# A change to a kernel

A Trainium2 kernel in raw Bass. Each change is traced through the code before it is run; then its result is given, and at the end why.

## The inputs

From the reference program:

~~~python
D_MODEL = 1024
BATCH = 1
SEQ = 512
DEPTH = 1
DEC_BATCH = 8
DEC_SEQ = 16
PAST_LEN = 1024
CHUNK = 64
GLA_BLOCK = 16
EPS = 1e-6
SSD_HEADS = 16
SSD_HEAD_DIM = 64
SSD_INNER = SSD_HEADS * SSD_HEAD_DIM
SSD_GROUPS = 2
SSD_STATE = 128
SSD_CONV = 4
SSD_CONV_DIM = SSD_INNER + 2 * SSD_GROUPS * SSD_STATE
GLA_HEADS = 4
GLA_DK = 128
GLA_DV = 256
GLA_RANK = 16
GLA_TAU = 16.0
ML_HEADS = 4
ML_DK = 256
ML_DV = 256
ML_INNER = ML_HEADS * ML_DV
FFN_HIDDEN = -(-8 * D_MODEL // (3 * 256)) * 256
IN_SPLITS = (SSD_INNER, SSD_CONV_DIM, SSD_HEADS,
             GLA_HEADS * GLA_DK, GLA_HEADS * GLA_DK, GLA_HEADS * GLA_DV,
             GLA_HEADS * GLA_DV, GLA_RANK,
             ML_HEADS * ML_DK, ML_HEADS * ML_DK, ML_INNER,
             ML_HEADS, ML_HEADS, ML_INNER,
             3 * D_MODEL)
IN_DIM = sum(IN_SPLITS)
kernel_name = 'gated_parallel_ssd_gla_mlstm_stream_step'
~~~

The reference program's inputs, by name, type and shape:

~~~text
x_prompt: float32 [1, 512, 1024]
x_sample: float32 [8, 16, 1024]
c_prompt: float32 [1, 1024]
c_sample: float32 [8, 1024]
state_ssd_conv: float32 [1, 8, 3, 1536]
state_ssd: float32 [1, 8, 16, 64, 128]
state_gla: float32 [1, 8, 4, 128, 256]
state_mlstm_c: float32 [1, 8, 4, 256, 256]
state_mlstm_n: float32 [1, 8, 4, 256]
state_mlstm_m: float32 [1, 8, 4]
w_ada: float32 [1, 1024, 6144]
b_ada: float32 [1, 6144]
g_pre_mix: float32 [1, 1024]
g_post_mix: float32 [1, 1024]
g_pre_ffn: float32 [1, 1024]
g_post_ffn: float32 [1, 1024]
w_in: float32 [1, 1024, 12840]
ssd_conv_w: float32 [1, 4, 1536]
ssd_conv_b: float32 [1, 1536]
ssd_dt_bias: float32 [1, 16]
ssd_a_log: float32 [1, 16]
ssd_d: float32 [1, 16]
ssd_norm: float32 [1, 1024]
gla_w_gate: float32 [1, 16, 512]
gla_b_gate: float32 [1, 512]
gla_norm: float32 [1, 1024]
ml_b_i: float32 [1, 4]
ml_b_f: float32 [1, 4]
ml_b_o: float32 [1, 1024]
ml_norm: float32 [1, 1024]
b_branch: float32 [1, 3072]
w_br_ssd: float32 [1, 1024, 1024]
w_br_gla: float32 [1, 1024, 1024]
w_br_ml: float32 [1, 1024, 1024]
w_out: float32 [1, 1024, 1024]
w_ffn_gate: float32 [1, 1024, 2816]
w_ffn_up: float32 [1, 1024, 2816]
w_ffn_down: float32 [1, 2816, 1024]
~~~

## The kernel

This version passes the check below. Parts that the changes do not touch are left out, as marked.

~~~python
from contextlib import ExitStack
import numpy as np
import concourse.bass as bass
from concourse import mybir
F32 = mybir.dt.float32
F32R = mybir.dt.float32r
BF16 = mybir.dt.bfloat16
ALU = mybir.AluOpType
ACT = mybir.ActivationFunctionType
AX = mybir.AxisListType.X
P = 128
D = 1024
KT = D // P
SEQ, DEC_B, DEC_S = 512, 8, 16
T = SEQ + DEC_B * DEC_S
NT = T // P
NPT = SEQ // P
HALF = T // 2
NSTREAM = 1 + DEC_B
# ... lines 20 to 27 left out
CB = 512
# ... lines 29 to 78 left out
    def sem(self, name):
        if name not in self.sems:
            self.sems[name] = self.stack.enter_context(self.nc.semaphore(self.tag + name))
        return self.sems[name]
# ... lines 83 to 97 left out
def over(ap, axis, n):
    ap = ap.unsqueeze(axis)
    shape = list(ap.shape)
    shape[axis] = n
    return ap.to_broadcast(shape)
def rows_of(ap, n):
    return ap.partition_broadcast(n)
ADA_FIRST = 2 * D // CB
ADA_ALL = 6 * D // CB
QUADS = 4
QW = QUADS * CB
def ada_product(nc, acc, c_t, w, k):
    for j in range(QUADS):
        last = nc.tensor.matmul(acc[j * 32:(j + 1) * 32, :], c_t[:, k, :], w[:, j * CB:(j + 1) * CB],
                                start=(k == 0), stop=(k == KT - 1))
    return last
# ... lines 114 to 119 left out
        self.nc, self.stack, self.tag, self.all, self.shared, self.own = nc, stack, tag, sems, shared, {}
        self.single = single
    def sem(self, name):
        if self.shared is None or name in self.single:
            return self.all.sem(self.tag + name)
        if name not in self.own:
            self.own[name] = self.shared.take()
        return self.own[name]
# ... lines 128 to 137 left out
class Stage:
    PREV = ()
# ... lines 140 to 143 left out
    def end(self, eng):
        eng.drain().then_inc(self.m.sem("finished"), 1)
CW = 256
WINO_BANK = (0, 1, 4, 2, 3, 0, 3)
class Chunk:
    def __init__(self, kind, how, pieces, dst=0, units=None):
        self.kind, self.how, self.pieces, self.dst = kind, how, pieces, dst
        self.n_units = units or (4 if kind == "CM" else NT)
class Projection:
# ... lines 153 to 158 stand in the diff
        E = m.sem
        self.raw = m.sb("raw", [P, 2, KT, CW])
        self.hi = m.sb("hi", [P, 2, KT, CW], F32R)
        self.lo = m.sb("lo", [P, 2, KT, CW], F32R)
        self.acc = m.ps("acc", [P, 2, 512])
        self.tm_out = m.sb("tm_out", [P, self.RING, CW])
        self.cm_out = m.sb("cm_out", [P, self.RING, HALF])
# ... lines 166 to 171 stand in the diff
        self.tabulate()
    def how(self, u):
        return self.chunks[self.units[u][0]].how
    def tabulate(self):
        U, N = len(self.units), len(self.chunks)
        self.first, self.final = [None] * N, [None] * N
        self.ring, self.nth, self.bank, self.rank = [], [], [], []
        seen, tm, cm, used = {}, 0, 0, [0] * 8
        for u, (n, x) in enumerate(self.units):
# ... lines 181 to 183 left out
            self.nth.append(seen.get(how, 0))
            seen[how] = self.nth[-1] + 1
# ... lines 186 to 194 stand in the diff
        u_out = self.first[self.first_of("out")]
        self.blocks, self.free_at, held, at = {}, {}, [None] * 8, None
        for n, c in enumerate(self.chunks):
# ... lines 198 to 240 left out
        self.index = {job: k for k, job in enumerate([(0, 0), (0, 1)] + [job for sp in self.splits for job in sp])}
# ... lines 242 to 245 left out
    def buffers(self, n):
        s = self.slot[n]
        if s >= 2:
            c = slice((s - 2) * CW, (s - 1) * CW)
            own = self.merge.yt[0]
            return self.raw_x[:, s - 2], own[0][:, :, c], own[1][:, :, c]
        return self.raw[:, s], self.hi[:, s], self.lo[:, s]
    def load(self, sp, n):
        s = self.slot[n]
        before = [k for k in range(n) if self.slot[k] == s]
# ... lines 256 to 264 left out
    def split_hi(self, act, n, q):
        if self.chunks[n].how in ("wino", "down"):
            return self.block_hi(act, n, q)
        raw, hi, _ = self.buffers(n)
# ... lines 269 to 276 left out
        self.nc.scalar.activation(hi[:, k, 0:w], raw[:, k, 0:w], ACT.Copy).then_inc(self.hi_done, 1)
    def split_lo(self, dve, n, q):
        if self.chunks[n].how in ("wino", "down"):
            return self.block_lo(dve, n, q)
        raw, hi, lo = self.buffers(n)
        w, k = self.width(n), slice(4 * q, 4 * q + 4)
        dve.wait_ge(self.hi_done, self.index[n, q] + 1)
        self.nc.vector.tensor_tensor(lo[:, k, 0:w], raw[:, k, 0:w], hi[:, k, 0:w].bitcast(F32), ALU.subtract
                                     ).then_inc(self.lo_done, 1)
# ... lines 286 to 294 left out
        own = self.blocks[n, q]
        flat = part[:].rearrange("p s k c -> p (s k c)")[:, own[0] * 512:(own[-1] + 1) * 512]
        return flat if self.chunks[n].how == "down" else flat.rearrange("p (k c) -> p k c", k=4)
    def block_hi(self, act, n, q):
# ... lines 299 to 303 left out
        self.nc.scalar.activation(self.block(self.hi, n, q), self.block_source(n, q), ACT.Copy).then_inc(self.hi_done, 1)
    def block_lo(self, dve, n, q):
        if self.chunks[n].how == "wino":
            self.ffn.sum(dve, n, q)
        dve.wait_ge(self.hi_done, self.index[n, q] + 1)
        self.nc.vector.tensor_tensor(self.block(self.lo, n, q), self.block_source(n, q),
                                     self.block(self.hi, n, q).bitcast(F32), ALU.subtract).then_inc(self.lo_done, 1)
    def out(self, u):
        b = self.bank[u]
        return self.acc[:, b] if b < 2 else self.mx[:, b - 2]
    def unit_out(self, n, x):
        return self.out(self.first[n] + x)[:, 0:HALF]
    def multiply(self, pe, u):
# ... lines 317 to 319 left out
        hi, lo = self.buffers(n)[1:] if c.how not in ("wino", "down") else (None, None)
        if c.how == "wino":
            pe.wait_ge(self.lo_done, self.index[n, x] + 1)
        elif u == self.first[n]:
            pe.wait_ge(self.lo_done, self.index[n, self.last_job[n]] + 1)
        if self.rank[u]:
            pe.wait_ge(self.read[self.bank[u]], self.rank[u])
# ... lines 327 to 330 left out
        ahi, alo = self.acts(c)
# ... lines 332 to 335 left out
        elif c.how == "up":
            self.norm.ready(pe, x)
        if c.kind == "CM":
# ... lines 339 to 347 stand in the diff
        else:
            tok = slice(x * P, (x + 1) * P)
            out = self.out(u)[:, 0:CW]
            for k in range(KT):
                nc.tensor.matmul(out, ahi[:, k, tok], lo[:, k], start=(k == 0), stop=False)
# ... lines 353 to 360 left out
    def evicted(self, eng, u):
        eng.wait_ge(self.read[self.bank[u]], self.rank[u] + 1)
    def act_unit(self, act, u):
# ... lines 364 to 369 left out
            self.act_late(act, u - 1)
        if u >= 2:
# ... lines 372 to 378 stand in the diff
            self.ring_free(act, u)
            if c.how == "copy_cm":
                nc.scalar.activation(out, acc[:, 0:HALF], ACT.Copy).then_inc(read, 1)
# ... lines 382 to 385 left out
        elif c.how in ("copy_tm", "silu_tm"):
# ... lines 387 to 389 left out
            if c.how == "copy_tm":
                nc.scalar.activation(out, acc[:, 0:CW], ACT.Copy).then_inc(read, 1)
            else:
                nc.scalar.activation(out, acc[:, 0:CW], ACT.Tanh, scale=0.5).then_inc(self.tanh_done, 1)
# ... lines 394 to 408 left out
    def act_late(self, act, u):
        how = self.how(u)
        if how == "bias_tm":
            out = self.tm_out[:, self.ring[u] % self.RING, :]
            self.evicted(act, u)
            self.nc.scalar.activation(out, out, ACT.Tanh, scale=0.5).then_inc(self.biased, 1)
# ... lines 415 to 424 left out
        if c.how in self.CM:
# ... lines 426 to 430 left out
        elif c.how in self.TM:
# ... lines 432 to 436 left out
    def dve_unit(self, dve, u):
        nc = self.nc
        n, x = self.units[u]
# ... lines 440 to 446 stand in the diff
            nc.vector.scalar_tensor_tensor(out, out, 1.0, acc[:, 0:CW], ALU.add, ALU.mult).then_inc(read, 1)
        elif c.how == "bias_tm":
# ... lines 449 to 470 left out
        if u and c.how not in ("wino", "down", "merge"):
            self.dve_late(dve, u - 1)
    def dve_late(self, dve, u):
        how = self.how(u)
# ... lines 475 to 498 left out
    def take_early(self, act, u):
        n, x = self.units[u]
        act.wait_ge(self.acc_full, u + 1)
        self.conv.take(act, self.chunks[n].dst + x // 2, x % 2, self.out(u), self.read[self.bank[u]])
    def warm_load(self, sp, n):
        self.load(sp, n)
# ... lines 505 to 513 stand in the diff
        r = self.ring[u]
        eng.wait_ge(self.cm_stored[r % self.RING], 16 * (r // self.RING + 1))
# ... lines 516 to 522 stand in the diff
        self.hi, self.lo, self.c_t, self.table, self.masks, self.table_src = *acts, c_t, table, masks, table_src
        self.c_all, self.x_rows, self.b_ada, self.mods, self.negs = c_all, x_rows, b_ada, mods, negs
        self.w_k = w_ada[0].rearrange("(k p) n -> p k n", p=P)
        self.x, self.xt = x, xt
        self.w = m.sb("w", [P, KT, QW])
        self.c_rows, self.c_silu = m.sb("c_rows", [NSTREAM, D]), m.sb("c_silu", [NSTREAM, D])
        self.junk = m.sb("junk", [P, D])
        self.bias, self.rows = m.sb("bias", [P, CB]), m.sb("rows", [P, CB])
        self.stat = m.sb("stat", [P, NT, 3])
        self.power = m.sb("power", [P, 1])
    def over(self, eng):
# ... lines 534 to 539 stand in the diff
            sp.dma_start(self.c_rows[s:NSTREAM if s else 1, :], self.c_all[s]).then_inc(E("c_in"), 16)
# ... lines 541 to 553 stand in the diff
    def act_start(self, act):
        E, nc = self.m.sem, self.nc
        self.conv.load_rows(act)
        act.wait_ge(E("c_in"), 32)
        nc.scalar.activation(self.c_silu[:], self.c_rows[:], ACT.Silu).then_inc(E("silu"), 1)
        for t in range(NT + 1):
# ... lines 560 to 563 left out
            if t:
                for q in range(2):
                    act.wait_ge(E("tr"), 2 * (t - 1) + q + 1)
                    nc.scalar.activation(self.xt[:, 4 * q:4 * q + 4, (t - 1) * P:t * P],
                                         self.mx[:, 2 * ((t - 1) % 2) + q, :].rearrange("p (k c) -> p k c", k=4), ACT.Copy
# ... lines 569 to 586 stand in the diff
        nc.gpsimd.memset(self.power[:], -0.5)
        pool.drain()
        for t in range(NT):
            pool.wait_ge(E("squared"), t + 1)
# ... lines 591 to 596 stand in the diff
        nc.vector.memset(self.c_t[:], 0.0)
        dve.drain()
        dve.wait_ge(E("ct_tr"), 1)
        nc.vector.tensor_copy(self.c_t[:, :, 0:NSTREAM], self.ct_ps).then_inc(E("c_t"), 1)
        for t in range(NT):
            dve.wait_ge(E("rstd"), t + 1)
# ... lines 603 to 637 stand in the diff
        nc.vector.tensor_copy(self.masks[:, 0, :], self.ident)
        nc.vector.tensor_copy(self.masks[:, 1:, :], self.negs)
    @property
    def ct_ps(self):
        return self.proj.acc[:, 0, 0:KT * NSTREAM].rearrange("p (k s) -> p k s", k=KT)
    def pe_start(self, pe):
        E, nc = self.m.sem, self.nc
# ... lines 645 to 650 left out
        for t in range(NT):
            pe.wait_ge(E("xs"), t + 1)
            for q in range(2):
                if t >= 2:
                    pe.wait_ge(E("turned"), 2 * (t - 2) + q + 1)
                for k in range(4):
                    last = nc.tensor.transpose(self.mx[:, 2 * (t % 2) + q, k * P:(k + 1) * P],
                                               self.x[:, t, (4 * q + k) * P:(4 * q + k + 1) * P], self.ident)
                last.then_inc(E("tr"), 1)
# ... lines 660 to 682 stand in the diff
    NR = NH + 5
    STEPS = [("conv", c) for c in range(XBC // P + 2)]
    def __init__(self, nc, m, consts, mx, keep, br_rows, sources, outs, early_rows, keep_cols):
        self.nc, self.m, self.ident, self.mx = nc, m, consts("ident"), mx
        self.sources, self.outs, self.br_rows = sources, outs, br_rows
        self.x_tm, self.b_tm, self.bc_cm, self.br_bias, self.norm_cols, self.g_cols, self.pre_cols = keep
        NC, NH, NR = self.NC, self.NH, self.NR
        self.rows, self.bias_rows = early_rows[0:NR, 0:XBC], early_rows[0:8 * KT, XBC:XBC + P]
        self.cols = keep_cols
# ... lines 692 to 694 left out
        self.conv = m.sb("conv", [P, 2, T])
# ... lines 696 to 698 left out
        E = m.sem
        self.rows_in, self.cols_tr, self.cols_ready = E("rows_in"), E("cols_tr"), E("cols_ready")
        self.summed, self.silu_done, self.tok_tr, self.tok_read = E("summed"), E("silu_done"), E("tok_tr"), E("tok_read")
        self.tail_read, self.taken, self.out_stored = E("tail_read"), E("taken"), E("out_stored")
    def bank(self, c):
# ... lines 704 to 713 left out
    def pe_start(self, pe):
# ... lines 715 to 718 left out
        self.nc.tensor.transpose(self.mx[:, 5, 384:384 + 8 * KT], self.bias_rows, self.ident[0:8 * KT, 0:8 * KT]
                                 ).then_inc(self.cols_tr, 1)
# ... lines 721 to 723 left out
    def dve_cols(self, dve):
        nc = self.nc
        dve.wait_ge(self.cols_tr, 1)
# ... lines 727 to 730 left out
        nc.vector.tensor_copy(self.cols[:], self.mx[:, 5, 0:self.NC * self.NR].rearrange(
            "p (c r) -> p c r", c=self.NC)).then_inc(self.cols_ready, 1)
        dve.wait_ge(self.cols_ready, 1)
    def take(self, act, c, half, acc, read):
        nc, s = self.nc, c % 2
        if half == 0:
            if c >= 2:
                act.wait_ge(self.summed, c - 1)
            nc.scalar.activation(self.raw_p[:, s, HIST:HIST + HALF], acc[:, 0:HALF], ACT.Copy).then_inc(read, 1)
# ... lines 740 to 742 left out
        nc.scalar.activation(self.raw_s[:, s, :, HIST:], acc[:, cut:HALF].rearrange("p (b t) -> p b t", b=DEC_B),
                             ACT.Copy).then_inc(read, 1)
        act.drain().then_inc(self.taken, 1)
    def dve(self, dve, step):
# ... lines 747 to 751 left out
        col = self.cols[:, c, :]
# ... lines 753 to 783 left out
        at = self.bank(c) * 512
# ... lines 785 to 794 left out
        at = self.bank(c) * 512
# ... lines 796 to 814 left out
    def over(self, eng):
        eng.wait_ge(self.tok_read, self.NC)
        eng.wait_ge(self.out_stored, 32)
class Ssd(Stage):
# ... lines 819 to 828 left out
        self.nc, self.m, self.consts, self.masks, self.mx = nc, m, consts, masks, mx
# ... lines 830 to 836 left out
        self.xdt, self.xt, self.xd = m.sb("xdt", [P, D]), m.sb("xt", [P, D]), m.sb("xd", [P, D])
# ... lines 838 to 851 left out
        rows = lambda ap: ap.rearrange("(c a) (g j h) q n -> a g c (h q) j n", a=2, g=G, h=2)
# ... lines 853 to 859 left out
    def half(self, ap, g):
        return ap[:, g * 512:(g + 1) * 512]
    def over(self, eng):
        E = self.m.sem
        eng.wait_ge(E("y_out0"), 16 * 3)
        eng.wait_ge(E("y_out1"), 16 * 2)
        eng.wait_ge(E("st_out"), 16)
        for s in range(2):
            eng.wait_ge(E("s_out%d" % s), 128)
# ... lines 869 to 873 left out
        E = self.m.sem
# ... lines 875 to 880 left out
        E, kind = self.m.sem, step[0]
# ... lines 882 to 912 left out
        E, nc = self.m.sem, self.nc
# ... lines 914 to 924 left out
        E, i, g = self.m.sem, gi // 2, gi % 2
# ... lines 926 to 930 left out
        E, nc, sm, kind = self.m.sem, self.nc, self.sm, step[0]
# ... lines 932 to 951 left out
        elif kind in ("a", "b"):
# ... lines 953 to 979 left out
        E, i = self.m.sem, qi // 4
# ... lines 981 to 983 left out
        for part, da in enumerate((self.da_hi[:].bitcast(F32), self.da_lo[:])):
# ... lines 985 to 987 left out
        E = self.m.sem
# ... lines 989 to 994 left out
        part = self.w[:, g, 4 * half:4 * half + 4, :]
# ... lines 996 to 998 left out
        E, i, g = self.m.sem, gi // 2, gi % 2
# ... lines 1000 to 1003 left out
        E, i, g = self.m.sem, gi // 2, gi % 2
# ... lines 1005 to 1012 left out
        E, i, g = self.m.sem, gi // 2, gi % 2
# ... lines 1014 to 1018 left out
        E, i, g = self.m.sem, gi // 2, gi % 2
# ... lines 1020 to 1025 left out
        E = self.m.sem
# ... lines 1027 to 1031 left out
    def dve(self, dve, step):
        E, nc, sm, kind = self.m.sem, self.nc, self.sm, step[0]
# ... lines 1034 to 1103 left out
        elif kind == "turn":
            own = lambda ap, a: ap.rearrange("p (c a t) -> p c a t", c=4, a=2)[:, :, a, :]
            tok = slice(self.LAST * P, NT * P)
# ... lines 1107 to 1130 left out
        E, nc, sq = self.m.sem, self.nc, self.sq[:, i % 2]
# ... lines 1132 to 1136 left out
        E, kind = self.m.sem, step[0]
# ... lines 1138 to 1142 left out
        E, nc = self.m.sem, self.nc
# ... lines 1144 to 1148 left out
        nc.tensor.matmul(out, self.masks("ident"), over(self.masks("negst" + late), 1, 4), start=True, stop=False)
        if qi >= 2:
            pe.wait_ge(E("w"), qi)
        for part in range(2):
# ... lines 1153 to 1155 left out
        E, i, g = self.m.sem, gi // 2, gi % 2
# ... lines 1157 to 1167 left out
    def pe(self, pe, step):
        E, nc, sm, kind = self.m.sem, self.nc, self.sm, step[0]
        H, cut, mx = self.H, NPT * self.H, self.mx
# ... lines 1171 to 1187 left out
        elif kind == "a":
            _, i, g = step
            gi, tok = 2 * i + g, slice(i * P, (i + 1) * P)
# ... lines 1191 to 1263 left out
class Gla(Stage):
    H, V, W, LAST = GLA_H, GLA_V, GLA_H * P, NT - 1
# ... lines 1266 to 1271 left out
    def __init__(self, nc, m, consts, mx, small_cm, pt, pm, w_gate, b_gate, state_in, state_prompt, state_sample, y_out,
                 landed, gr_landed):
        self.nc, self.m, self.consts, self.mx, self.small_cm = nc, m, consts, mx, small_cm
        self.pm, self.w_gate, self.b_gate, self.y_out, self.landed = pm, w_gate, b_gate, y_out, landed
        self.gr_landed = gr_landed
        H, V, W = self.H, self.V, self.W
# ... lines 1278 to 1292 left out
        rows = lambda ap: ap.rearrange("(c a) h k v -> a h k c v", a=2)
# ... lines 1294 to 1301 left out
    def out(self, h):
        return self.mx[:, 4 + h // 2, (h % 2) * self.V:(h % 2 + 1) * self.V]
# ... lines 1304 to 1309 left out
    def over(self, eng):
        E = self.m.sem
        eng.wait_ge(E("y_out"), 16 * NT)
        eng.wait_ge(E("st_out"), 16)
        for s in range(self.SB):
            eng.wait_ge(E("s_out%d" % s), 32)
    def load(self, sp, i):
        E, s, tok = self.m.sem, i % 2, slice(i * P, (i + 1) * P)
# ... lines 1318 to 1322 left out
        E, s, tok = self.m.sem, i % 2, slice(i * P, (i + 1) * P)
# ... lines 1324 to 1332 left out
        E = self.m.sem
# ... lines 1334 to 1336 left out
        E, kind = self.m.sem, step[0]
# ... lines 1338 to 1373 left out
        E = self.m.sem
# ... lines 1375 to 1381 left out
        E, nc, kind = self.m.sem, self.nc, step[0]
# ... lines 1383 to 1420 left out
        E, nc, sq = self.m.sem, self.nc, self.sq
# ... lines 1422 to 1426 left out
        E, nc, kind, W = self.m.sem, self.nc, step[0], self.W
# ... lines 1428 to 1456 left out
        E, nc, n = self.m.sem, self.nc, self.NL[i]
# ... lines 1458 to 1477 left out
        E, nc, n = self.m.sem, self.nc, self.NL[i]
# ... lines 1479 to 1489 left out
        E = self.m.sem
# ... lines 1491 to 1501 left out
        E, nc, kind, H = self.m.sem, self.nc, step[0], self.H
# ... lines 1503 to 1562 left out
        E, nc, kind, H, V = self.m.sem, self.nc, step[0], self.H, self.V
# ... lines 1564 to 1590 left out
    def pe_tile(self, pe, i, t):
        E, nc, n, H = self.m.sem, self.nc, self.NL[i], self.H
        qk, v, ident = self.qk[:, i % 2], self.v[:, i % 2], self.consts("ident")
# ... lines 1594 to 1648 left out
class Mlstm(Stage):
# ... lines 1650 to 1652 left out
    G, F, MI, WI, EM, WT, DC, DEN, REC = range(9)
# ... lines 1654 to 1662 left out
        self.nc, self.m, self.consts, self.masks, self.mx, self.small_tm = nc, m, consts, masks, mx, small_tm
# ... lines 1664 to 1687 left out
        rows = lambda ap: ap.rearrange("(c e) h (a p) k -> e h c p a k", e=2, p=P)
        self.c_rows, self.c_new_rows = rows(c_in), rows(out_sample[0])
    def over(self, eng):
        E = self.m.sem
        eng.wait_ge(E("y_out"), 16 * NT)
        eng.wait_ge(E("pc_out"), 16 * self.H)
        eng.wait_ge(E("p_out"), 16 * (self.H + 3))
        for s in range(3):
            eng.wait_ge(E("c_out%d" % s), 64 * ((self.NI - s + 2) // 3))
    def load(self, sp, i):
        E, s, tok = self.m.sem, i % 2, slice(i * P, (i + 1) * P)
# ... lines 1699 to 1702 left out
        E = self.m.sem
# ... lines 1704 to 1716 left out
        E = self.m.sem
# ... lines 1718 to 1720 left out
        E, kind, H = self.m.sem, step[0], self.H
# ... lines 1722 to 1770 left out
    def act_squares(self, act, i):
        E = self.m.sem
# ... lines 1773 to 1775 left out
        for h in range(self.H):
            self.nc.scalar.activation(self.junk[:, h], self.y[:, h * self.V:(h + 1) * self.V], ACT.Square,
                                      scale=self.sm[:, i % 2, self.REC, h:h + 1], accum_out=self.sq[:, 0, h:h + 1])
        act.drain().then_inc(E("squared"), 1)
    def act(self, act, step):
        E, nc, kind, H = self.m.sem, self.nc, step[0], self.H
# ... lines 1782 to 1790 left out
        elif kind == "wts":
# ... lines 1792 to 1799 left out
            for h in range(H):
                last = nc.scalar.activation(self.w[:, h, :], self.mx[:, 1, h * P:(h + 1) * P], ACT.Exp,
                                            bias=self.u[:, i, h:h + 1])
# ... lines 1803 to 1844 left out
        E, nc, sq = self.m.sem, self.nc, self.sq
# ... lines 1846 to 1858 left out
        E, nc, sm = self.m.sem, self.nc, self.sm[:, i % 2]
# ... lines 1860 to 1874 left out
        E = self.m.sem
# ... lines 1876 to 1885 left out
        E, nc, kind, H = self.m.sem, self.nc, step[0], self.H
# ... lines 1887 to 2001 left out
        self.nc.tensor.matmul(out, self.masks("ident"), over(self.masks(mask + late), 1, self.H), start=True, stop=False)
        for h in range(self.H):
            last = self.nc.tensor.matmul(out[:, h * P:(h + 1) * P], over(k[:, h], 1, P), self.consts("ident"),
                                         start=False, stop=(h == self.H - 1))
        return last
    def pe(self, pe, step):
        E, nc, kind, H, mx = self.m.sem, self.nc, step[0], self.H, self.mx
        ident = self.consts("ident")
# ... lines 2010 to 2145 left out
class AdaRest(Stage):
# ... lines 2147 to 2149 left out
    def __init__(self, nc, m, consts, mx, c_t, w_ada, b_ada, mod, mod_cols, g_cols, more):
        self.mx, self.ident, self.mod_cols, self.g_cols = mx, consts("ident"), mod_cols, g_cols
        self.nc, self.m, self.c_t, self.mod, self.acc = nc, m, c_t, mod, mx[:, 5, :]
        self.w_k = w_ada[0].rearrange("(k p) n -> p k n", p=P)
        self.b_src = b_ada[0, ADA_FIRST * CB:]
        self.w = m.sb("w", [P, self.NB, QW])
        self.rows = m.sb("rows", [P, self.NG, CB])
        self.w_in = [m.sem("in0"), m.sem("in1")] + more
        self.b_in, self.product, self.row_done, self.stored = (m.sem("b_in"), m.sem("product"), m.sem("row_done"),
                                                               m.sem("stored"))
# ... lines 2160 to 2166 stand in the diff
        c = ADA_FIRST * CB + (n // KT) * QW
        sp.dma_start(self.w[:, n % self.NB], self.w_k[:, n % KT, c:c + QW]).then_inc(self.w_in[n % self.NB], 16)
    def sp(self, sp, step):
        if step[0] == "cols":
            return
        n = step[1]
        if n == 0:
            for g in range(self.NG):
                for j in range(QUADS):
                    c = (g * QUADS + j) * CB
                    sp.dma_start(self.rows[j * 32:(j + 1) * 32, g, :], rows_of(self.b_src[c:c + CB], 32)
                                 ).then_inc(self.b_in, 16)
# ... lines 2179 to 2182 left out
        if n + 1 == self.NG * KT:
            sp.wait_ge(self.row_done, self.NG)
            for g in range(self.NG):
                for j in range(QUADS):
                    c = (ADA_FIRST + g * QUADS + j) * CB
                    sp.dma_start(self.mod[:, c:c + CB], self.rows[j * 32:j * 32 + NSTREAM, g, :]).then_inc(self.stored, 16)
# ... lines 2189 to 2191 left out
        at = D + part * D + k * P
        return at // QW, (at % QW) // CB, at % CB
    def pe(self, pe, step):
        if step[0] == "cols":
            pe.wait_ge(self.row_done, self.NG)
            for part in range(2):
                if part:
                    pe.wait_ge(self.m.sem("cols_tr"), 1)
# ... lines 2200 to 2204 left out
                pe.drain().then_inc(self.m.sem("cols_tr"), 1)
            return
        n = step[1]
        pe.wait_ge(self.w_in[n % self.NB], 16 * (n // self.NB + 1))
        if n == KT:
            pe.wait_ge(self.row_done, 1)
        ada_product(self.nc, self.acc, self.c_t, self.w[:, n % self.NB], n % KT).then_inc(self.product, 1)
    def dve(self, dve, step):
        if step[0] == "cols":
            dve.wait_ge(self.m.sem("cols_tr"), 2)
            for h in range(2):
                k, cols = slice(4 * h, 4 * h + 4), self.turned(h)[:, :, :, 0:NSTREAM]
# ... lines 2217 to 2221 left out
        if n % KT == KT - 1:
            g = n // KT
            dve.wait_ge(self.b_in, 16 * QUADS * self.NG)
            dve.wait_ge(self.product, KT * (g + 1))
# ... lines 2226 to 2231 left out
class Small(Stage):
    STEPS = [("small", 0)]
    def __init__(self, nc, m, consts, mx, small_cm, small_tm, last_unit, proj):
        self.nc, self.m, self.mx, self.ident = nc, m, mx, consts("ident")
        self.small_cm, self.small_tm, self.last_unit, self.proj = small_cm, small_tm, last_unit, proj
    def over(self, eng):
# ... lines 2238 to 2244 stand in the diff
        last.then_inc(self.m.sem("tr"), 1)
    def dve(self, dve, step):
# ... lines 2247 to 2254 left out
class Merge(Stage):
# ... lines 2256 to 2258 left out
        self.nc, self.m, self.mx, self.ident = nc, m, mx, consts("ident")
        self.ys, self.gt, self.norm_cols, self.proj, self.first = ys, gt, norm_cols, proj, first
        own = m.sb("yt_hi", [P, KT, T], F32R), m.sb("yt_lo", [P, KT, T], F32R)
        self.yt = [own, acts, own]
        self.acts = acts
        self.merged = m.sb("merged", [P, KT, T])
        proj.raw_x = m.sb("raw_x", [P, 2, KT, CW])
# ... lines 2266 to 2270 left out
    def over(self, eng):
        pass
    def load_y(self, sp, n):
        E = self.m.sem
# ... lines 2275 to 2279 left out
        E = self.m.sem
# ... lines 2281 to 2310 left out
    def act(self, act, step):
# ... lines 2312 to 2316 left out
        for k in range(KT):
            last = self.nc.scalar.activation(self.yt[i][0][:, k, t * P:(t + 1) * P],
                                             self.mx[:, 2 * (n % 2) + k // 4, (k % 4) * P:(k % 4 + 1) * P], ACT.Copy,
                                             scale=self.norm_cols[:, i * KT + k:i * KT + k + 1])
# ... lines 2321 to 2335 left out
    def ready(self, pe, nth):
        i, c = nth // 16, nth % 16
        if c < 2:
            pe.wait_ge(self.m.sem("yt_lo"), i * NT + (3 if c == 0 else NT))
# ... lines 2340 to 2357 left out
    def split_hi(self, act, nth):
        E = self.m.sem
        hi, _, src = self.split(nth)
# ... lines 2361 to 2363 left out
    def split_lo(self, dve, nth):
        E = self.m.sem
        hi, lo, src = self.split(nth)
        dve.wait_ge(E("m_hi"), nth - 32 + 1)
        self.nc.vector.tensor_tensor(lo, src, hi.bitcast(F32), ALU.subtract).then_inc(E("m_lo"), 1)
class Norm(Stage):
# ... lines 2370 to 2386 left out
    def over(self, eng):
        pass
# ... lines 2389 to 2448 left out
    def dve(self, dve, step):
# ... lines 2450 to 2468 left out
        elif kind == "turn":
# ... lines 2470 to 2473 left out
            wide = lambda part, q: self.mod_cols[:, part, 4 * q:4 * q + 4, s].unsqueeze(3).to_broadcast([P, 4, n, P // n])
# ... lines 2475 to 2498 left out
    def ready(self, pe, x):
        pe.wait_ge(self.m.sem("lo"), 2 * 3 if x // 2 == 0 else 2 * NT)
class Ffn(Stage):
    NG = FF // P
    STEPS = [("turned", k) for k in range(5)] + [("start", 0), ("rows", 0), ("x1", 0)] + [("last", t) for t in range(NT)]
    FIRST = 3
    P1, U, V, W, G0, G1, F0, F1 = range(8)
    HELD = 3
# ... lines 2507 to 2520 left out
    def over(self, eng):
        pass
# ... lines 2523 to 2549 left out
    def product(self, k, n, x):
        return self.f[:, k % 2] if self.proj.chunks[n].how == "up" else self.temps[:, self.F1 if x // 2 else self.F0]
# ... lines 2552 to 2560 left out
    def split_lo(self, dve, k, n, x):
        E = self.m.sem
        dve.wait_ge(E("f_hi"), k + 1)
        self.nc.vector.tensor_tensor(self.place(1, n, x), self.product(k, n, x), self.place(0, n, x).bitcast(F32),
                                     ALU.subtract).then_inc(E("f_lo"), 1)
# ... lines 2566 to 2583 left out
    def multiply_quarter(self, pe, n, x, out, acc_full):
# ... lines 2585 to 2587 left out
        if x in (1, 0, 5):
            ks, tok = (slice(4, 8), slice(0, HALF)) if x == 0 else (slice(0, 4), slice(0, HALF)) if x == 1 else \
                (slice(4, 8), second)
            ahi, alo = hi[:, ks, tok], lo[:, ks, tok]
        else:
            part = {2: 0, 4: 2, 6: 1, 3: 3}[x]
            pe.wait_ge(self.m.sem("t_lo"), part + 1)
            ahi, alo = self.t_hi[:, part], self.t_lo[:, part]
# ... lines 2596 to 2616 left out
    def dve_quarter(self, dve, u, n, x, acc, read):
        E, nc, proj, w = self.m.sem, self.nc, self.proj, self.proj.chunks[n].dst - self.FIRST
        bank, free = lambda q: proj.unit_out(n, q), lambda q: proj.read[WINO_BANK[q]]
# ... lines 2620 to 2646 left out
    def multiply(self, pe, nth, n, x, out, acc_full):
# ... lines 2648 to 2650 left out
        tok, col = slice(t * P, (t + 1) * P), slice(c * CB, (c + 1) * CB)
# ... lines 2652 to 2717 left out
    def act(self, act, step):
# ... lines 2719 to 2724 left out
        for c in range(2):
            col = slice(c * CB, (c + 1) * CB)
# ... lines 2727 to 2742 left out
    def dve(self, dve, step):
# ... lines 2744 to 2753 left out
        for c in range(2):
            col = slice(c * CB, (c + 1) * CB)
# ... lines 2756 to 2764 left out
    def sp_tile(self, sp, t):
        E = self.m.sem
        for c in range(2):
            col = slice(c * CB, (c + 1) * CB)
# ... lines 2769 to 2786 left out
def layer(nc, products, consts, masks, act_hi, act_lo, proj, a, outs, c_t, mod, scratch, shared, x_rows, y_rows):
    pt, pm, gt, ys = scratch
    small_cm, small_tm, br_bias, norm_cols, g_cols, mod_cols, pre_cols, mods, table, x, xt, early_rows = shared
# ... lines 2790 to 2803 left out
    with ExitStack() as keep:
# ... lines 2805 to 2810 left out
        with ExitStack() as own:
            conv = Convolution(nc, area(own, "cv_", early), consts, mx, (x_tm, b_tm, bc_cm, br_bias, norm_cols, g_cols, pre_cols),
# ... lines 2813 to 3064 left out
def kernel(**inputs):
# ... lines 3066 to 3073 left out
    args["table"] = nc.dram_tensor("in_table", (P, CONST_ALL + (len(MASKS) - 1) * P), F32, kind="ExternalInput").ap()
# ... lines 3075 to 3078 left out
~~~

## The check

Each version is built for the chip and then run in the instruction-level simulator with its race detector on. The run must end, and the outputs must be finite and agree with the reference within bounds. A version can fail by a data race, a semaphore race, a deadlock, NaN or inf, wrong values, a read of memory that it has not written, or a refusal by the build. The simulator fills memory that was never written with NaN and refuses most reads of bytes that still belong to an earlier tile.

## Change 1, to the kernel above

~~~diff
--- before.py
+++ after.py
@@ -153,6 +153,7 @@
     RING = 4
     TM = ("copy_tm", "silu_tm", "bias_tm")
     CM = ("copy_cm", "gate_cm")
+    OPENING = (2, 3)
     def __init__(self, nc, m, chunks, order, pt, pm, gt):
         self.nc, self.m, self.chunks, self.units = nc, m, chunks, order
         self.pt, self.pm, self.gt = pt, pm, gt
@@ -166,6 +167,7 @@
         self.hi_done, self.lo_done, self.acc_full = E("hi_done"), E("lo_done"), E("acc_full")
         self.loaded = [E("loaded%d" % s) for s in range(4)]
         self.read = [E("read%d" % b) for b in range(2)]
+        self.opening_read = E("opening_read")
         self.tanh_done, self.biased = E("tanh_done"), E("biased")
         self.tm_stored = [E("tm_stored%d" % r) for r in range(self.RING)]
         self.cm_stored = [E("cm_stored%d" % r) for r in range(self.RING)]
@@ -186,9 +188,10 @@
             self.ring.append(cm if how in self.CM else tm if how in self.TM else None)
             cm, tm = cm + (how in self.CM), tm + (how in self.TM)
             b = WINO_BANK[x] if how == "wino" else u % 2 if how != "down" else 5 + x if x < 3 else (x - 3) % 4
+            b = 2 + u if u in self.OPENING else b
             self.bank.append(b)
             self.rank.append(used[b])
-            used[b] += how != "down" or x >= Ffn.HELD
+            used[b] += (how != "down" or x >= Ffn.HELD) and u not in self.OPENING
         self.tm, self.cm = tm, cm
         self.slot, self.load_count, counts, std = [], [], [0] * 4, []
         self.splits, self.loads = [[] for _ in range(U)], [[] for _ in range(U)]
@@ -339,9 +342,9 @@
             half, j = (x // 2, x % 2) if c.how == "up" else (x % 2, x // 2)
             tok, col = slice(half * HALF, (half + 1) * HALF), slice(j * P, (j + 1) * P)
             out = self.out(u)[:, 0:HALF]
-            for k in range(KT):
+            for k in range(4 if n == 0 else 0, KT):
                 if n == 0:
-                    self.head.ready(pe, u, x, k)
+                    self.head.ready(pe, x, k)
                 nc.tensor.matmul(out, lo[:, k, col], ahi[:, k, tok], start=(k == 0), stop=False)
                 nc.tensor.matmul(out, hi[:, k, col], alo[:, k, tok], start=False, stop=False)
                 last = nc.tensor.matmul(out, hi[:, k, col], ahi[:, k, tok], start=False, stop=(k == KT - 1))
@@ -372,7 +375,7 @@
             self.act_store(act, u - 2)
             if self.units[u - 2][1] == 6 and self.how(u - 2) == "wino":
                 self.ffn.split_hi(act, 2 * self.chunks[self.units[u - 2][0]].dst + 1, self.units[u - 2][0], 2)
-        acc, read = self.out(u), self.read[self.bank[u]]
+        acc, read = self.out(u), self.opening_read if u in self.OPENING else self.read[self.bank[u]]
         if c.how in self.CM:
             out = self.cm_out[:, self.ring[u] % self.RING, :]
             act.wait_ge(self.acc_full, u + 1)
@@ -440,7 +443,7 @@
         c = self.chunks[n]
         for k, q in self.splits[u]:
             self.split_lo(dve, k, q)
-        acc, read = self.out(u), self.read[self.bank[u]]
+        acc, read = self.out(u), self.opening_read if u in self.OPENING else self.read[self.bank[u]]
         if c.how == "silu_tm":
             out = self.tm_out[:, self.ring[u] % self.RING, :]
             dve.wait_ge(self.tanh_done, self.nth[u] + 1)
@@ -505,9 +508,23 @@
     def warm_hi(self, act):
         for q in range(2):
             self.split_hi(act, 0, q)
-    def warm_lo(self, dve):
-        for q in range(2):
-            self.split_lo(dve, 0, q)
+    def warm_lo(self, dve, q):
+        self.split_lo(dve, 0, q)
+    def first_half(self, pe, u):
+        nc = self.nc
+        n, x = self.units[u]
+        hi, lo = self.buffers(n)[1:]
+        ahi, alo = self.acts(self.chunks[n])
+        half, j = x % 2, x // 2
+        tok, col = slice(half * HALF, (half + 1) * HALF), slice(j * P, (j + 1) * P)
+        out = self.out(u)[:, 0:HALF]
+        if u == 0:
+            pe.wait_ge(self.lo_done, self.index[n, 0] + 1)
+        for k in range(4):
+            self.head.ready(pe, x, k)
+            nc.tensor.matmul(out, lo[:, k, col], ahi[:, k, tok], start=(k == 0), stop=False)
+            nc.tensor.matmul(out, hi[:, k, col], alo[:, k, tok], start=False, stop=False)
+            nc.tensor.matmul(out, hi[:, k, col], ahi[:, k, tok], start=False, stop=False)
     def warm_prime(self, dve):
         pass
     def store_landed(self, eng, u):
@@ -516,7 +533,7 @@
     def first_of(self, how):
         return [n for n, c in enumerate(self.chunks) if c.how == how][0]
 class Head(Stage):
-    ORDER = [(0, k) for k in range(KT)] + [(2, 0)] + [(1, k) for k in range(KT)]
+    ORDER = [[(0, 4 * h + k) for k in range(4)] + [(2, h)] + [(1, 4 * h + k) for k in range(4)] for h in range(2)]
     def __init__(self, nc, m, consts, mx, proj, conv, acts, c_t, table, masks, table_src, c_all, x_rows, w_ada, b_ada,
                  mods, negs, x, xt):
         self.nc, self.m, self.mx, self.ident, self.proj, self.conv = nc, m, mx, consts("ident"), proj, conv
@@ -534,6 +551,8 @@
         pass
     def w_in(self, k):
         return self.m.sem("w_in%d" % k)
+    def half(self, w, h):
+        return w.rearrange("p (a h c) -> p a h c", a=2, h=2)[:, :, h]
     def sp_start(self, sp):
         E = self.m.sem
         for s in range(2):
@@ -541,13 +560,15 @@
         sp.dma_start(self.table[:, 0:P], self.table_src[:, 0:P]).then_inc(E("ident_in"), 16)
         for t in range(NT):
             sp.dma_start(self.x[:, t], self.x_rows(t)).then_inc(E("x_in%d" % t), 16)
-        for k in range(KT):
-            sp.dma_start(self.w[:, k], self.w_k[:, k, 0:QW]).then_inc(self.w_in(k), 16)
-            if k == 1:
-                for j in range(QUADS):
-                    sp.dma_start(self.bias[j * 32:(j + 1) * 32, :], rows_of(self.b_ada[0, j * CB:(j + 1) * CB], 32)
-                                 ).then_inc(E("b_in"), 16)
         self.proj.load(sp, 0)
+        for h in range(2):
+            for k in range(KT):
+                sp.dma_start(self.half(self.w[:, k], h), self.half(self.w_k[:, k, 0:QW], h)).then_inc(self.w_in(k), 16)
+                if h == 0 and k == 1:
+                    for g in range(QUADS):
+                        c = g % 2 * D + g // 2 * CB
+                        sp.dma_start(self.bias[g * 32:(g + 1) * 32, :], rows_of(self.b_ada[0, c:c + CB], 32)
+                                     ).then_inc(E("b_in"), 16)
         self.proj.load(sp, 1)
         sp.dma_start(self.table[:, P:], self.table_src[:, P:CONST_ALL]).then_inc(E("table_in"), 16)
         sp.dma_start(self.negs, self.table_src[:, CONST_ALL:].rearrange("p (j c) -> p j c", c=P)).then_inc(E("table_in"), 16)
@@ -569,18 +590,20 @@
                                          ).then_inc(E("turned"), 1)
         self.proj.warm_hi(act)
         act.drain()
-        act.wait_ge(E("cols"), 1)
-        for part, k in self.ORDER:
-            if part == 2:
-                act.wait_ge(E("moved"), 1)
-                last = nc.scalar.activation(self.hi[:, :, SEQ:T], self.xt[:, :, SEQ:T], ACT.Copy)
-            else:
-                at = (slice(None), k, slice(0, HALF) if part == 0 else slice(HALF, SEQ))
-                last = nc.scalar.activation(self.hi[at], self.xt[at], ACT.Identity, bias=self.mods[:, 0, k, 0:1],
-                                            scale=self.mods[:, 1, k, 0:1])
-            last.then_inc(E("hi"), 1)
-            if (part, k) in ((0, KT - 1), (1, 2)):
-                self.proj.take_early(act, 1 if part else 0)
+        for h in range(2):
+            act.wait_ge(E("cols"), h + 1)
+            for part, k in self.ORDER[h]:
+                if part == 2:
+                    act.wait_ge(E("moved"), h + 1)
+                    at = (slice(None), slice(4 * h, 4 * h + 4), slice(SEQ, T))
+                    last = nc.scalar.activation(self.hi[at], self.xt[at], ACT.Copy)
+                else:
+                    at = (slice(None), k, slice(0, HALF) if part == 0 else slice(HALF, SEQ))
+                    last = nc.scalar.activation(self.hi[at], self.xt[at], ACT.Identity, bias=self.mods[:, 0, k, 0:1],
+                                                scale=self.mods[:, 1, k, 0:1])
+                last.then_inc(E("hi"), 1)
+        for u in range(2):
+            self.proj.take_early(act, u)
         self.end(act)
     def pool_start(self, pool):
         E, nc, stat = self.m.sem, self.nc, self.stat
@@ -591,6 +614,14 @@
             nc.gpsimd.tensor_scalar(stat[:, t, 1:2], stat[:, t, 0:1], 1.0 / D, EPS, ALU.mult, ALU.add)
             pool.drain()
             nc.gpsimd.tensor_tensor(stat[:, t, 2:3], stat[:, t, 1:2], self.power[:], ALU.pow).then_inc(E("rstd"), 1)
+        for h in range(2):
+            k = slice(4 * h, 4 * h + 4)
+            own = self.xt[:, k, SEQ:T].rearrange("p k (b s) -> p k b s", b=DEC_B)
+            wide = lambda part: self.mods[:, part, k, 1:NSTREAM].unsqueeze(3).to_broadcast([P, 4, DEC_B, DEC_S])
+            pool.wait_ge(E("cols"), h + 1)
+            nc.gpsimd.tensor_tensor(own, own, wide(1), ALU.mult)
+            pool.drain()
+            nc.gpsimd.tensor_tensor(own, own, wide(0), ALU.add).then_inc(E("moved"), 1)
         self.end(pool)
     def dve_start(self, dve):
         E, nc = self.m.sem, self.nc
@@ -603,35 +634,32 @@
             nc.vector.tensor_scalar(self.x[:, t], self.x[:, t], self.stat[:, t, 2:3], None, ALU.mult).then_inc(E("xs"), 1)
         self.conv.dve_cols(dve)
         dve.wait_ge(E("b_in"), 16 * QUADS)
-        dve.wait_ge(E("product"), 1)
-        nc.vector.tensor_tensor(self.rows[:], self.proj.acc[:, 1], self.bias[:], ALU.add).then_inc(E("rows"), 1)
-        dve.wait_ge(E("cols_tr"), 1)
-        for j in range(QUADS):
-            part, k = j // 2, slice(4 * (j % 2), 4 * (j % 2) + 4)
-            cols = self.mx[:, j, 0:4 * 32].rearrange("p (k s) -> p k s", k=4)[:, :, 0:NSTREAM]
-            if part == 0:
-                nc.vector.tensor_copy(self.mods[:, 0, k], cols)
-            else:
-                nc.vector.scalar_tensor_tensor(self.mods[:, 1, k], cols, 1.0, over(self.conv.pre_cols[:, k], 2, NSTREAM),
-                                               ALU.add, ALU.mult)
-        dve.drain().then_inc(E("cols"), 1)
-        self.proj.warm_lo(dve)
-        own = self.xt[:, :, SEQ:T].rearrange("p k (b s) -> p k b s", b=DEC_B)
-        wide = lambda part: self.mods[:, part, :, 1:NSTREAM].unsqueeze(3).to_broadcast([P, KT, DEC_B, DEC_S])
-        for n, (part, k) in enumerate(self.ORDER):
-            if part == 2:
-                nc.vector.tensor_tensor(own, own, wide(1), ALU.mult)
-                dve.drain()
-                nc.vector.tensor_tensor(own, own, wide(0), ALU.add).then_inc(E("moved"), 1)
-            dve.wait_ge(E("hi"), n + 1)
-            if part == 2:
-                at = (slice(None), slice(None), slice(SEQ, T))
-            else:
-                at = (slice(None), k, slice(0, HALF) if part == 0 else slice(HALF, SEQ))
-                nc.vector.tensor_scalar(self.xt[at], self.xt[at], self.mods[:, 1, k, 0:1], self.mods[:, 0, k, 0:1],
-                                        ALU.mult, ALU.add)
-                dve.drain()
-            nc.vector.tensor_tensor(self.lo[at], self.xt[at], self.hi[at].bitcast(F32), ALU.subtract).then_inc(E("lo"), 1)
+        for h in range(2):
+            if h:
+                self.proj.warm_lo(dve, 1)
+            own = slice(64 * h, 64 * h + 64)
+            dve.wait_ge(E("product"), h + 1)
+            nc.vector.tensor_tensor(self.rows[own], self.mx[own, 4 + h, :], self.bias[own], ALU.add).then_inc(E("rows"), 1)
+            if h == 0:
+                self.proj.warm_lo(dve, 0)
+            dve.wait_ge(E("cols_tr"), h + 1)
+            k = slice(4 * h, 4 * h + 4)
+            cols = self.mx[:, h, 0:8 * 32].rearrange("p (a k s) -> p a k s", a=2, k=4)[:, :, :, 0:NSTREAM]
+            nc.vector.tensor_copy(self.mods[:, 0, k], cols[:, 0])
+            nc.vector.scalar_tensor_tensor(self.mods[:, 1, k], cols[:, 1], 1.0, over(self.conv.pre_cols[:, k], 2, NSTREAM),
+                                           ALU.add, ALU.mult)
+            dve.drain().then_inc(E("cols"), 1)
+            for n, (part, k) in enumerate(self.ORDER[h]):
+                dve.wait_ge(E("hi"), len(self.ORDER[0]) * h + n + 1)
+                if part == 2:
+                    at = (slice(None), slice(4 * h, 4 * h + 4), slice(SEQ, T))
+                else:
+                    at = (slice(None), k, slice(0, HALF) if part == 0 else slice(HALF, SEQ))
+                    nc.vector.tensor_scalar(self.xt[at], self.xt[at], self.mods[:, 1, k, 0:1], self.mods[:, 0, k, 0:1],
+                                            ALU.mult, ALU.add)
+                    dve.drain()
+                nc.vector.tensor_tensor(self.lo[at], self.xt[at], self.hi[at].bitcast(F32), ALU.subtract
+                                        ).then_inc(E("lo"), 1)
         self.conv.dve_start(dve)
         self.end(dve)
         dve.wait_ge(E("table_in"), 32)
@@ -660,23 +688,37 @@
         self.conv.pe_start(pe)
         pe.wait_ge(E("c_t"), 1)
         for k in range(KT):
-            pe.wait_ge(self.w_in(k), 16)
-            last = ada_product(nc, self.proj.acc[:, 1], self.c_t, self.w[:, k], k)
-        last.then_inc(E("product"), 1)
-        pe.wait_ge(E("rows"), 1)
+            self.product(pe, 0, k)
         pe.wait_ge(E("turned"), 2 * NT)
-        for j in range(QUADS):
-            rows = slice(32 * j, 32 * j + 32)
+        self.columns(pe, 0)
+        pe.wait_ge(self.conv.cols_ready, 1)
+        for u, ks in enumerate(((0, 1), (2, 3, 4), (5, 6), (7,))):
+            for k in ks:
+                self.product(pe, 1, k)
+            if u == QUADS - 1:
+                self.columns(pe, 1)
+            self.proj.first_half(pe, u)
+        self.end(pe)
+    def product(self, pe, h, k):
+        pe.wait_ge(self.w_in(k), 16 * (h + 1))
+        for part in range(2):
+            g, c = 2 * h + part, part * D + h * CB
+            last = self.nc.tensor.matmul(self.mx[32 * g:32 * g + 32, 4 + h, :], self.c_t[:, k, :], self.w[:, k, c:c + CB],
+                                         start=(k == 0), stop=(k == KT - 1))
+        if k == KT - 1:
+            last.then_inc(self.m.sem("product"), 1)
+    def columns(self, pe, h):
+        pe.wait_ge(self.m.sem("rows"), h + 1)
+        for part in range(2):
+            g = 2 * h + part
+            rows = slice(32 * g, 32 * g + 32)
             for k in range(4):
-                last = nc.tensor.transpose(self.mx[:, j, k * 32:(k + 1) * 32], self.rows[rows, k * P:(k + 1) * P],
-                                           self.ident[rows, rows])
-        pe.drain().then_inc(E("cols_tr"), 1)
-        self.end(pe)
-    def ready(self, pe, u, x, k):
-        if x == 0:
-            pe.wait_ge(self.m.sem("lo"), k + 1)
-        elif u == 2:
-            pe.wait_ge(self.m.sem("lo"), KT + 1 + k + 1)
+                self.nc.tensor.transpose(self.mx[:, h, (4 * part + k) * 32:(4 * part + k + 1) * 32],
+                                         self.rows[rows, k * P:(k + 1) * P], self.ident[rows, rows])
+        pe.drain().then_inc(self.m.sem("cols_tr"), 1)
+    def ready(self, pe, x, k):
+        if x < 2:
+            pe.wait_ge(self.m.sem("lo"), len(self.ORDER[0]) * (k // 4) + 5 * x + k % 4 + 1)
 class Convolution(Stage):
     NC = XBC // P
     NH = DEC_B * HIST
@@ -2160,7 +2202,7 @@
     def over(self, eng):
         eng.wait_ge(self.stored, 16 * QUADS * self.NG)
     def begin(self, eng):
-        eng.wait_ge(self.PREV[0].m.sem("cols_tr"), 1)
+        eng.wait_ge(self.PREV[0].m.sem("cols_tr"), 2)
     def load(self, sp, n):
         if n >= self.NB:
             sp.wait_ge(self.product, n - self.NB + 1)
@@ -2238,7 +2280,7 @@
         pass
     def pe(self, pe, step):
         for u in (self.last_unit - 1, self.last_unit):
-            pe.wait_ge(self.proj.read[u % 2], u // 2 + 1)
+            self.proj.evicted(pe, u)
         for t in range(NT):
             last = self.nc.tensor.transpose(self.mx[:, 0, t * SMALL:(t + 1) * SMALL],
                                             self.small_cm[:, t * P:(t + 1) * P], self.ident[0:SMALL, 0:SMALL])
~~~

### Trace

1. Hunks in order.
 - `OPENING = (2, 3)` and semaphore `opening_read`.
 - Units 2 and 3 get bank `2 + u` = 4, 5, that is `mx[:, 2]` and `mx[:, 3]`, and no longer count in `used`.
 - `multiply` for chunk 0 runs k = 4..7 only.
 - `act_unit` and `dve_unit` pick `opening_read`.
 - `warm_lo` takes q, and `first_half` issues k = 0..3.
 - `ORDER` becomes two lists of 9.
 - `half` is new. The `w` loads are split in two per k, both on `w_in(k)`, and the bias rows are reordered.
 - ACT loops over h, and `take_early` moves to the end.
 - Pool takes the `moved` arithmetic.
 - DVE loops over h.
 - PE gets `product` (banks `mx[:, 4+h]`), `columns` (bank `mx[:, h]`) and a new `ready`.
 - AdaRest `begin` waits for `cols_tr` 2, and Small uses `evicted`.

2. Bank ranks. Units 0 and 1 have rank 0 and leave used[0] = used[1] = 1. Units 2 and 3 have rank 0 in banks 4 and 5 and leave `used` unchanged. Unit 4 has bank 0 and rank 1, so it waits for `read[0]` ≥ 1, which unit 0's eviction gives. Small's old constant `u // 2 + 1` would be one too high; `evicted` uses rank + 1, which matches. The next writers of `mx[:, 2]` and `mx[:, 3]` after units 2 and 3 lie in the left-out convolution lines, so their order cannot be settled here.

3. Opening matmuls. Do k = 0..3 and 4..7 form one group? `first_half` has `start=(k == 0)` and never stops; `multiply` has k ≥ 4, no start, and stop at k = 7. Units 0..3 sit in four different banks: acc 0, acc 1, mx 2, mx 3. No other start touches those banks in between: `product` writes mx 4 and 5, and `columns` writes mx 0 and 1. The partial sums survive.

4. Counts of `lo`. `ORDER[h]` has 9 entries: four of part 0, one of part 2, four of part 1. For x = 0, k = 0 the wait is 1; x = 0, k = 3 gives 4; x = 1, k = 0 gives 6; x = 1, k = 7 gives 9 + 5 + 3 + 1 = 18. These are the positions of the slices, and the 320-column second half also needs the sample entry (5 or 14), which is earlier. The old `ready` waited at u = 2 for the second half and had no wait at u = 1, so the printed waits fit an order x = 0, 2, 1, 3. Under it, x = 2 and 3 follow a unit that has already waited for the same half.

5. Deadlock. PE needs `rows` 1, then gives `cols_tr` 1. DVE gives `cols` 1, ACT and Pool give `hi` and `moved`, and DVE gives `lo` 1..9. PE meanwhile issues product(1, 0..1), first_half(0), product(1, 2..4), first_half(1), product(1, 5..6), first_half(2), which needs `lo` 9, then product(1, 7) and columns(1). DVE reaches `rows` 2 after its nine entries and `warm_lo(1)`, with `hi_done` 2 from `warm_hi`. Nothing in that chain needs `columns(1)` beforehand. No cycle.

6. Pool arithmetic. It reads `xt` and `mods`, both in SBUF, after `cols` h+1. That follows PE's wait for `turned` 10, so ACT's writes have landed. A `pool.drain()` stands between the multiply and the add. ACT copies after `moved` h+1, and DVE reads after ACT's `hi`. Legal and ordered.

7. Products. For g = 2h + part the columns are part·1024 + h·512: 0, 1024, 512, 1536. The bias uses `g % 2 * D + g // 2 * CB`: the same four. `half` selects a·1024 + h·512, again the same. Output quadrants are distinct column tiles. Bank mx 5 held the convolution columns, and `pe.wait_ge(self.conv.cols_ready, 1)` precedes product(1, 0).

8. Completion of the split loads. SP runs `for h in range(2): for k in range(KT): sp.dma_start(...).then_inc(self.w_in(k), 16)` with no wait in that loop. So `w_in(0)` has two DMAs, the ninth weight DMA issued behind the first, both possibly in flight. PE's first wait is `pe.wait_ge(self.w_in(k), 16 * (h + 1))` = 16 for h = 0. Is 16 reached only by the first DMA? The Trainium skill, in "DMA: Bandwidth & Descriptors", says that a DMA posts up to 16 separate increments from engines that finish independently, that completion is not FIFO per issuing engine, and that with two DMAs in flight on one semaphore a wait for the first 16 can pass before the first has fully landed. With, say, 15 increments of the first and 1 of the second, the wait passes while one engine's share of the first half is missing.

9. Does any other edge order them? The h = 1 DMA writes other columns, so SP has no buffer to wait for, and `product` is not waited for by SP. `proj.load(sp, 0)` now stands before both and orders nothing between them. The earlier text had one DMA per `w_in(k)` and a wait for 16, its full total. Other Head waits are totals: `c_in` 32 for two, `b_in` 64 for four, `table_in` 32 for two. AdaRest shares a semaphore across loads, but `sp.wait_ge(self.product, n - self.NB + 1)` follows the consumption of the previous one. The 16 on `w_in(k)` is a partial wait with nothing behind it, for all eight k.

10. `columns`. For h = 0, part 0 transposes partitions 0:32 and part 1 partitions 32:64, both into `mx[:, 0, ...]`, columns 0:128 and 128:256, all four quadrants. These are different row tiles in one bank, with no wait between them; the only drain comes after both. The old loop gave each row tile its own bank, `self.mx[:, j, ...]`. The skill's PSUM page says that different row tiles may not access one bank at the same time, and that software must keep them apart. AdaRest has `if part: pe.wait_ge(self.m.sem("cols_tr"), 1)` fed by PE's own drain, which separates its parts. So a PSUM bank conflict is open here too, in columns(0) and again in columns(1).

11. `cols` layout on DVE: `(a k s)` with a = part, k = 4 and s = 32 matches offset (4·part + k)·32. Values would be right if the accesses were ordered.

12. Weighing. Values, counts and progress hold. Two faults remain. The partial wait on `w_in(0)` stands at product(0, 0), ahead of columns(0) in PE's stream, and is structural on every schedule. The row-tile conflict in `mx[:, 0]` comes later and would be the failure if the check takes DMAs of one queue as ordered. The forecast is a semaphore race on `w_in`, with the bank conflict as the second candidate.

Verdict before the run: it fails with a semaphore race (chance of passing: 8 in 100).

### Result

The version failed with a semaphore race.

~~~text
SemaphoreRace: PE (I-7995) waits for semaphore $213 mx_opening25 >= 16, which can be met by SP (I-20618) (incremented it to 16) and also by SP (I-20630) (incremented it to 32): on hardware the wait may pass after either.
~~~

## Trying a fix

Steps 8 and 9 found it: PE's wait for 16 on `mx_opening25`, a `w_in(k)`, races with SP's I-20630, the second half load (32) behind I-20618. SP must order that load behind the first's completion. Step 10's two row tiles sharing one bank are mended as well.

~~~diff
--- before.py
+++ after.py
@@ -564,4 +564,6 @@
         for h in range(2):
             for k in range(KT):
+                if h:
+                    sp.wait_ge(self.w_in(k), 16)
                 sp.dma_start(self.half(self.w[:, k], h), self.half(self.w_k[:, k, 0:QW], h)).then_inc(self.w_in(k), 16)
                 if h == 0 and k == 1:
@@ -645,7 +647,7 @@
             dve.wait_ge(E("cols_tr"), h + 1)
             k = slice(4 * h, 4 * h + 4)
-            cols = self.mx[:, h, 0:8 * 32].rearrange("p (a k s) -> p a k s", a=2, k=4)[:, :, :, 0:NSTREAM]
-            nc.vector.tensor_copy(self.mods[:, 0, k], cols[:, 0])
-            nc.vector.scalar_tensor_tensor(self.mods[:, 1, k], cols[:, 1], 1.0, over(self.conv.pre_cols[:, k], 2, NSTREAM),
+            cols = lambda a: self.mx[:, a, 0:4 * 32].rearrange("p (k s) -> p k s", k=4)[:, :, 0:NSTREAM]
+            nc.vector.tensor_copy(self.mods[:, 0, k], cols(0))
+            nc.vector.scalar_tensor_tensor(self.mods[:, 1, k], cols(1), 1.0, over(self.conv.pre_cols[:, k], 2, NSTREAM),
                                            ALU.add, ALU.mult)
             dve.drain().then_inc(E("cols"), 1)
@@ -714,5 +716,5 @@
             rows = slice(32 * g, 32 * g + 32)
             for k in range(4):
-                self.nc.tensor.transpose(self.mx[:, h, (4 * part + k) * 32:(4 * part + k + 1) * 32],
+                self.nc.tensor.transpose(self.mx[:, part, k * 32:(k + 1) * 32],
                                          self.rows[rows, k * P:(k + 1) * P], self.ident[rows, rows])
         pe.drain().then_inc(self.m.sem("cols_tr"), 1)
~~~

SP issues each second load only after the first reached 16, so its increments follow those that PE's wait counts; no semaphore is added, and SP waits only for DMAs already issued. The transposes of the two parts now use banks 0 and 1; `rows` 2 follows DVE's first reads, so reuse is ordered. The main remaining risk is the next writer of `mx[:, 2]` and `mx[:, 3]`, in left-out lines. Chance of passing: 71 in 100.

The patched version passed the check.

The run confirms that the race is gone; the patched version was not run on a chip. The patch cures it with more order than needed: each second load waits on SP, giving up its overlap with the first and holding back later SP loads. "SP must order that load" is too strong: separate semaphores for the two halves would also meet the rule. No run tested the bank hunks alone, so no run shows the fault they address; they rest on the rule for row tiles in step 10.

## Why change 1 failed

A wait for at least a count allows a later increment when that increment is ordered after the wait or after the increments counted; here it followed neither. Before the change each `w_in(k)` had one DMA, and 16 was its full total. The Trainium skill's DMA page says engines finish independently, so on a chip PE could read `w` before part of it lands.

The trace in hindsight. The forecast was right. Step 8 decided it, and step 9 excluded any other ordering edge. The first result settles the doubt in step 12: the check does not take the second DMA's increments as ordered after the first's because SP issued both. Step 10's second fault, two row tiles writing one bank in `columns`, is not shown by the message. The patched version gives the two parts separate banks, but that was not run separately, so whether the check would have refused the shared bank stays open. Step 2 left later writers of `mx[:, 2]` and `mx[:, 3]` to left-out lines, and the patched version passed with them as they stand. Step 4 inferred the unit order 0, 2, 1, 3 from the old waits.

To carry over. When more than one DMA can be in flight on one semaphore, check that every wait on it asks for the total of all DMAs that can be in flight; otherwise group the DMAs so that the wait can be for that total, give each its own semaphore, or order the second after the consumer's wait or after the increments that this wait counts.
